# A change to a kernel

A Trainium2 kernel in raw Bass. Each change is traced through the code before it is run; then its result is given, and at the end why.

## The inputs

From the reference program:

~~~python
D_MODEL = 1024
BATCH = 1
SEQ = 128
DEPTH = 2
DEC_BATCH = 1
DEC_SEQ = 512
PAST_LEN = 128
GRID_W = 64
N_HEADS = 8
HEAD_K = 128
HEAD_V = 128
HK = N_HEADS * HEAD_K
HV = N_HEADS * HEAD_V
QKV_W = 2 * HK + HV
N_PROJ = QKV_W + HV + 4 * N_HEADS
CONV_K = 5
CHUNK = 64
POOL_WINDOWS = (2, 4, 8, 16)
N_POOL_GROUPS = 4
GC = D_MODEL // N_POOL_GROUPS
D_FF = 2816
N_EXPERTS = 8
TOP_K = 2
D_FF_E = 1408
N_DN = (DEPTH + 1) // 2
N_POOL = DEPTH // 2
N_DENSE = (DEPTH + 1) // 2
N_MOE = DEPTH // 2
ALPHA = (2.0 * DEPTH) ** 0.25
BETA_INIT = (8.0 * DEPTH) ** -0.25
EPS = 1e-6
kernel_name = 'hybrid_deltanet_pool_dit_step'
_drawn_inputs = setup_inputs
def setup_inputs(seed: int = 0) -> dict:
    key = jax.random.key(seed)
    ks = jax.random.split(key, 32)
    f32 = jnp.float32
    def nrm(k, shape, s):
        return jax.random.normal(k, shape, f32) * s
    dt = jnp.exp(jax.random.uniform(ks[12], (N_DN, 2, N_HEADS), f32, math.log(1e-3), math.log(1e-1)))
    return {
        'x_prompt': nrm(ks[0], (BATCH, SEQ, D_MODEL), 1.0),
        'x_sample': nrm(ks[1], (DEC_BATCH, DEC_SEQ, D_MODEL), 1.0),
        'state_dn': nrm(ks[2], (DEC_BATCH, N_DN, 2, N_HEADS, HEAD_K, HEAD_V), 0.1),
        'c': nrm(ks[3], (DEC_BATCH, D_MODEL), 1.0),
        'c_ctx': nrm(ks[4], (D_MODEL,), 1.0),
        'ada_w': nrm(ks[5], (DEPTH, D_MODEL, 6 * D_MODEL), 0.5 * D_MODEL ** -0.5),
        'ada_b': nrm(ks[6], (DEPTH, 6 * D_MODEL), 0.02),
        'ln_g': 1.0 + nrm(ks[7], (DEPTH, 2, D_MODEL), 0.02),
        'ln_b': nrm(ks[8], (DEPTH, 2, D_MODEL), 0.02),
        'dn_w_in': nrm(ks[9], (N_DN, D_MODEL, N_PROJ), D_MODEL ** -0.5),
        'dn_conv': nrm(ks[10], (N_DN, CONV_K, QKV_W), CONV_K ** -0.5),
        'dn_a_log': jnp.log(jax.random.uniform(ks[11], (N_DN, 2, N_HEADS), f32, 1.0, 16.0)),
        'dn_dt_bias': dt + jnp.log(-jnp.expm1(-dt)),
        'dn_norm_g': 1.0 + nrm(ks[13], (N_DN, HEAD_V), 0.02),
        'dn_w_out': nrm(ks[14], (N_DN, HV, D_MODEL), HV ** -0.5 * BETA_INIT),
        'pool_w': nrm(ks[15], (N_POOL, N_POOL_GROUPS, GC, GC), GC ** -0.5 * BETA_INIT),
        'pool_b': nrm(ks[16], (N_POOL, D_MODEL), 0.02),
        'pool_scale': 1.0 + nrm(ks[17], (N_POOL, D_MODEL), 0.02),
        'ffn_w_gu': nrm(ks[18], (N_DENSE, D_MODEL, 2 * D_FF), D_MODEL ** -0.5),
        'ffn_w_down': nrm(ks[19], (N_DENSE, D_FF, D_MODEL), D_FF ** -0.5 * BETA_INIT),
        'moe_router': nrm(ks[20], (N_MOE, D_MODEL, N_EXPERTS), D_MODEL ** -0.5),
        'moe_w_gu': nrm(ks[21], (N_MOE, N_EXPERTS, D_MODEL, 2 * D_FF_E), D_MODEL ** -0.5),
        'moe_w_down': nrm(ks[22], (N_MOE, N_EXPERTS, D_FF_E, D_MODEL), D_FF_E ** -0.5 * BETA_INIT),
    }
def setup_inputs(seed=0):
    import zlib
    import numpy as np
    out = dict(_drawn_inputs(seed))
    spreads = {}
    factors = {'state_dn': 8.0, 'dn_norm_g': 8.0, 'pool_b': 8.0, 'pool_scale': 8.0}
    for name, (base, spread) in spreads.items():
        noise = np.random.default_rng([zlib.crc32(name.encode()), seed]).standard_normal(out[name].shape)
        drawn = base * np.exp(spread * noise) if base else spread * noise
        out[name] = __import__('jax').numpy.asarray(drawn.astype(out[name].dtype))
    for name, factor in factors.items():
        out[name] = (out[name] * factor).astype(out[name].dtype)
    return out
~~~

## The kernel

This version passes the check below. Parts that the changes do not touch are left out, as marked.

~~~python
from contextlib import ExitStack
import numpy as np
import concourse.bass as bass
from concourse import mybir
F32 = mybir.dt.float32
F32R = mybir.dt.float32r
I32 = mybir.dt.int32
U32 = mybir.dt.uint32
ALU = mybir.AluOpType
ACT = mybir.ActivationFunctionType
AX = mybir.AxisListType
P = 128
D = 1024
KD = D // P
T = 5
NT = T * P
H = 8
# ... lines 18 to 20 left out
WINDOWS = (2, 4, 8, 16)
ALPHA = (2.0 * 2) ** 0.25
EPS = 1e-6
RING = 3
# ... lines 25 to 32 left out
ORDER = (1, 0, 2, 3)
PROJ = (5, 7)
UNITS = 8
# ... lines 36 to 39 left out
IDENT, LT, ONES = range(3)
POOL = 3
N_CONST = POOL + 2 * len(WINDOWS)
LE, GE, GT = range(N_CONST, N_CONST + 3)
LEVEL = GT + 1
HB = P // 2
IDC = LEVEL + LEVELS - 1
N_ALL = IDC + 1
def shape_constants():
# ... lines 49 to 65 left out
    for kind, seg in enumerate((P, GRID_W)):
        for g, w in enumerate(WINDOWS):
            for t in range(P):
                base = t // seg * seg
                lo, hi = max(t - w // 2, base), min(t - w // 2 + w, base + seg)
# ... lines 71 to 73 left out
class Ring:
    def __init__(self):
        self.base = 0
    def slot(self, k):
        return (self.base + k) % RING
    def loaded(self, k, i=0, per=0):
        return 32 * ((self.base + k) // RING + 1) + i * (32 * (per // RING))
# ... lines 81 to 95 left out
def backbone(nc, A, out_prompt, out_sample, out_state, mod_dram, xs_dram, ys_dram, xpark, combo_dram):
    with ExitStack() as ctx:
        def sb(name, shape, dt=F32):
            return ctx.enter_context(nc.sbuf_tensor(name, shape, dt))
        def sem(name):
            return ctx.enter_context(nc.semaphore(name))
        ctx_all = ctx
        ctx = ExitStack()
# ... lines 104 to 108 left out
        ctx = ctx_all
        cm = sb("cm", [P, N_CONST, P])
        x = sb("x", [P, T, D])
        ctx = ExitStack()
        wring_lo = sb("wring_lo", [P, RING, 4, 512], F32R)
        ctx.close()
# ... lines 115 to 121 stand in the diff
        wab = sb("wab", [P, KD, 32])
        rw = sb("rw", [P, KD, 8])
        dtb = sb("dtb", [P, 16])
        alog = sb("alog", [P, 16])
        ngcol = sb("ngcol", [P, 1])
        gates5 = sb("gates5", [P, 12, T, 16])
        ss = sb("ss", [P, 8, T])
        mhalf = sb("mhalf", [P, T])
        lnst = sb("lnst", [P, T, 2, 6])
        lnmv = sb("lnmv", [P, T, 2])
        rstd = sb("rstd", [P, 2, T])
        ln0_raw = sb("ln0_raw", [P, 6, KD])
        ln0_combo = sb("ln0_combo", [P, 4, KD])
        ctx = ExitStack()
        late_mod = sb("late_mod", [P, 2, 512])
        ctx.close()
        ctx = ctx_all
        rt = sb("rt", [P, 12, T, 8])
        before = sb("before", [P, 3, T, 12])
        cnt = sb("cnt", [P, 4, 24])
# ... lines 142 to 146 left out
        zeros = sb("zeros", [P, 256])
        ctx = ExitStack()
        cmd = sb("cmd", [P, N_ALL - N_CONST, P])
# ... lines 150 to 152 left out
        xh = sb("xh", [P, KD, NT], F32R)
        xl = sb("xl", [P, KD, NT], F32R)
        cv = sb("cv", [P, 4, 644])
        big = sb("big", [P, H * NT + 2 * NT])
# ... lines 157 to 162 stand in the diff
        sb("below_span_low", [P, 3864])
        span_low = sb("span_low", [P, 2, NT], F32R)
# ... lines 165 to 167 left out
        ctx = ExitStack()
# ... lines 169 to 177 left out
        ctx = ExitStack()
# ... lines 179 to 183 left out
        ctx = ExitStack()
# ... lines 185 to 202 left out
        ctx = ExitStack()
# ... lines 204 to 213 left out
        ctx = ctx_all
        xs_stage = x
        def carve(buf, off, n, **dims):
            ap = buf[:, off:off + n]
            if not dims:
                return ap
# ... lines 220 to 225 stand in the diff
        offd = carve(spare, 0, 2 * NC, d=2, t=NC)
        vt = carve(spare, 640, 2 * NC, d=2, t=NC)
        inv = carve(spare, 1280, 2 * NC, d=2, t=NC)
# ... lines 229 to 237 left out
        xT = carve(scratch, 1944, KD * NT, k=KD, t=NT)
# ... lines 239 to 260 left out
        def mod_acc(g):
            return oT[:, MOD_HOME[g], 0:512] if g < 4 else late_mod[:, g - 4, :]
# ... lines 263 to 266 left out
        def chunk_hi(q):
            return odd_chunk_hi if q % 2 else even_chunk_hi
        def chunk_of(buf, q):
            return buf[:, (KD + q) % RING, 0:2, :].rearrange("p a (b n) -> p (a b) n", n=P)
# ... lines 271 to 274 left out
        PP = [ctx.enter_context(nc.psum_tensor(f"pp{i}", [P, 1024], F32)) for i in range(4)]
        def bank(i):
            return PP[i // 2][:, 512 * (i % 2):512 * (i % 2) + 512]
        names = """consts_in x_in small_in once_ps cond_ready ada_ps ada_sb bias_in mod_out mod_zero
# ... lines 279 to 282 left out
            s_upd sp_ready state_in state_out sqo_done sso_done rno_step og_step ogT_ps oT_ready res_ps res_step
            ln_step ln_rstd poolT_ps poolT_sb pool_ps route_step route_act final_out pool_const
# ... lines 285 to 291 stand in the diff
        F = [{n: sem(f"{n}{l}") for n in ("gu_ps", "sil_done", "h_done", "hT_ps", "hTh_ready", "hTl_ready",
                                          "down_ps", "half_done", "y_copied", "y_out", "xs_in", "xsT_ps",
                                          "xTh_ready", "xTl_ready") if l or n not in ("xs_in", "y_out")} for l in range(2)]
        slot_split = [sem(f"slot_split_{half}") for half in ("first", "second")]
# ... lines 296 to 304 left out
        ident = cm[:, IDENT, :]
# ... lines 306 to 316 left out
        AB0, SPA, SPB, G_, BETA, EG, EK, EL, EKB, TMP, MINUS_EG, T2 = range(12)
        LB, G_LOW = AB0, T2
# ... lines 319 to 341 left out
        def _(sp):
            ring = Ring()
# ... lines 344 to 349 stand in the diff
                if n:
                    return [(dst[:, 0:n, :], src[:, 0:n, :]), (dst[:, n:2 * n, :], src[:, n:2 * n, :])]
                return [(dst[:, :, 0:w], src[:, :, 0:w]), (dst[:, :, w:2 * w], src[:, :, w:2 * w])]
            def fill(k, parts, i=0, per=0, l=None):
                if l is None:
                    sp.wait_ge(S["slot_free"], ring.freed(k, i, per))
                if l == 0 and i == 0 and k < RING:
                    sp.wait_ge(S["slot_free"], ring.freed(k))
                elif l and isinstance(i, int) and i == 0 and 0 < k < RING:
                    sp.wait_ge(S["slot_free"], 2 * (ring_of[0].base + k) + 2 * RING)
                for half, pieces in enumerate(parts(ring.slot(k))):
                    if l is not None:
# ... lines 362 to 384 stand in the diff
                    dst = chunk_of(wring, q)
                    return [quarters(dst[:, 4 * a:4 * a + 4, :], A["dn_w_in"][hd + KD * c][:, 4 * a:4 * a + 4, :])
                            for a in range(2)]
                fill(q, parts)
            def ada_loads(lo, hi):
                for i in range(lo, hi):
                    layer, c0 = MOD_GROUPS[1 + i // 16]
                    k, half = i // 2 % KD, i % 2
                    if i >= RING:
                        sp.wait_ge(S["ada_ps"], 1 + (i - RING) // 2 + 1)
                    sp.dma_start(ada_buf(i), A["ada_w"][layer][k * P:(k + 1) * P, c0 + 1024 * half:c0 + 1024 * half + 1024]
                                 .rearrange("p (b n) -> p b n", b=2)).then_inc(ada_in[i % RING], 16)
            out_ring = Ring()
            out_ring.base = KD + CHUNKS * H
            def out_load(k, half, n, h):
                s = out_ring.slot(k)
                for dst, src in quarters(wring[:, s, 2 * half:2 * half + 2, :],
                                         A["dn_w_out"][0].rearrange("(k p) n -> p k n", p=P)[:, h:h + 2, 512 * n:512 * n + 512]):
                    sp.dma_start(dst, src).then_inc(slot_loaded[s][half], 16)
            def out_skip(k, half):
# ... lines 405 to 412 stand in the diff
            for hd in range(H):
                for b, ahead in enumerate((2, 3, None, 4, 5)):
                    i = 2 * (BURSTS * hd + b) + RING
# ... lines 416 to 419 left out
                    elif ahead and q < CHUNKS * H + RING:
                        k = q - CHUNKS * H
                        sp.wait_ge(S["slot_free"], 2 * (KD + CHUNKS * H + k + 1))
                        out_load(k, 0, 0, 2 * k)
            sp.wait_ge(S["ada_ps"], 1 + BURSTS * H)
# ... lines 425 to 445 left out
            def expert_fill(l, e, k, gu_w, down_w):
                if k < 12:
                    j, a = k // 2, k % 2
                    w = 512 if j < 5 else 256
                    def parts(s):
                        src = [gu_w[4 * j + 2 * a + b] if j < 5 else gu_w[20 + a][:, 512 * b:512 * b + 512] for b in range(2)]
# ... lines 452 to 533 left out
            for k in range(2):
                for split in slot_split:
                    sp.wait_ge(split, k + 1 + 18 * 8 + 36)
                for half in slot_loaded[ring.slot(k)]:
                    sp.sem_inc(half, 32)
# ... lines 539 to 547 left out
        def _(pe):
            ring = Ring()
            pe.sem_inc(S["slot_free"], 2 * RING)
            def slot(k, i=0, per=0):
                for half in slot_loaded[ring.slot(k)]:
# ... lines 553 to 597 stand in the diff
                return slice(HB * t, HB * t + HB)
# ... lines 599 to 602 left out
            def project(h, lo, hi):
                for i in range(lo, hi):
                    pos, k = i // UNITS, i % UNITS
                    b0, b1 = proj_banks(h, pos)
                    q = CHUNKS * h + pos
                    if k == 0:
                        if pos == 0:
                            pe.wait_ge(S["chunk_low_pool"], h + 1)
                        else:
                            pe.wait_ge(S["chunk_low_dve"], 3 * h + pos)
                        if pos == 0 and h:
                            pe.wait_ge(S["ex_ready"], 2 * h)
# ... lines 615 to 621 stand in the diff
                                           start=(k == 0 and n == 0), stop=(k == KD - 1 and n == 2))
                            if k == 0 and (pos or h == 1) and n == 0 and side == 0:
                                mm.then_inc(S["slot_free"], 2)
                    if k == KD - 1:
                        mm.then_inc(S["q_k_v_ps"], 1)
            def mod_burst(b):
                k, out = b % KD, bank(1 + 2 * (b % 2))
                for i in (2 * b, 2 * b + 1):
                    pe.wait_ge(ada_in[i % RING], 16 * (i // RING + 1))
                if b >= 2:
                    pe.wait_ge(S["ada_sb"], b)
# ... lines 633 to 865 left out
            def scan(h):
# ... lines 867 to 911 left out
                solve(h, 4)
# ... lines 913 to 920 stand in the diff
            for kind, (mf, mb) in enumerate(((LE, GE), (GT, LT), (ONES, ONES))):
                pe.matmul(cum[:, kind, :, 0:8], cmat(mf), gf, start=True, stop=True)
                mm = pe.matmul(cum[:, kind, :, 8:16], cmat(mb), gb, start=True, stop=True)
            mm.then_inc(S["once_ps"], 1)
# ... lines 925 to 962 left out
            pe.sem_inc(S["slot_free"], 4)
# ... lines 964 to 975 left out
            pe.sem_inc(S["slot_free"], 4)
# ... lines 977 to 1175 left out
            pe.sem_inc(S["slot_free"], 4)
# ... lines 1177 to 1211 left out
        def _(pool):
# ... lines 1213 to 1264 left out
            def k_decayed(h, d):
# ... lines 1266 to 1268 left out
                elif d == 0:
                    pool.wait_ge(S["gate_step"], 12)
                pool.tensor_tensor(per_tile(kdec(d)), per_tile(kn), col_bc(gcol(EKB, d, h)), ALU.mult)\
# ... lines 1272 to 1278 stand in the diff
            gate_masks(0)
            k_scale(0)
            chunk_low(CHUNKS)
# ... lines 1282 to 1377 left out
        def _(act):
            act.sem_inc(S["oT_ready"], 1)
            act.sem_inc(S["state_out"], 1)
            for l in range(2):
                for n in ("hTh_ready", "xTh_ready", "y_copied"):
                    act.sem_inc(F[l][n], 1)
            act.sem_inc(F[1]["y_out"], 1)
            act.wait_ge(S["once_ps"], 1)
            act.wait_ge(S["mod_zero"], 2)
            act.activation(cs[:, :, 0:2], PP[3][:, 0:16].rearrange("p (r k) -> p k r", r=2), ACT.Silu)\
                .then_inc(S["cond_ready"], 1)
            def load_bias(g):
                layer, c0 = MOD_GROUPS[g]
                for r in range(2):
                    act.dma_start(mod_rows(g, r), A["ada_b"][layer][c0:c0 + 2048].rearrange("(j n) -> j n", n=512))\
                        .then_inc(S["bias_in"], 16)
            def store_mod(g):
                layer, c0 = MOD_GROUPS[g]
                act.wait_ge(S["ada_sb"], 1 + last_burst(g))
                for r in range(2):
# ... lines 1398 to 1440 stand in the diff
                    act.wait_ge(S["conv_step"], 15 * (h - 1) + 5 * (pos + 1))
                else:
                    act.wait_ge(S["pool_const"], 2)
# ... lines 1444 to 1447 left out
                act.activation(cbuf[:, c, 6 + HALF:6 + NT], bank(b1)[:, 0:HALF], ACT.Copy).then_inc(S["conv_in"], 1)
            def z_silu(h, side):
# ... lines 1450 to 1455 left out
                src = bank(3) if h else bank(side)
# ... lines 1457 to 1547 left out
            def scan(h):
# ... lines 1549 to 1588 left out
                if h + 2 < H:
                    chunk_high(CHUNKS * (h + 2) + 1)
# ... lines 1591 to 1601 stand in the diff
            k_squares(0)
            conv_silu(0, 1)
            act.wait_ge(S["gate_step"], 11)
# ... lines 1605 to 1763 left out
            for t in range(T):
# ... lines 1765 to 1767 left out
                act.activation(pT[:, t % 2, :], PP[t % 2][:, :], ACT.Copy).then_inc(S["poolT_sb"], 1)
            def first_high(k, s):
                act.wait_ge(slot_loaded[ring_of[1].slot(k)][s], ring_of[1].loaded(k))
# ... lines 1771 to 1774 left out
            for t in range(T):
                if t == 3:
                    first_high(1, 0)
                    first_high(1, 1)
# ... lines 1779 to 1789 stand in the diff
            ffn(1)
# ... lines 1791 to 1796 left out
            for t in range(T):
                for i in range(2):
                    act.activation(gate_diag[:, t, i, :], ident, ACT.Copy, scale=gates2[:, i, t:t + 1]).then_inc(S["end_act"], 1)
            for t in range(T):
                square_sum(t)
        @block.vector
# ... lines 1803 to 1855 stand in the diff
            bc16 = lambda a: a.rearrange("p (o h) -> p o h", o=1).to_broadcast([P, T, 16])
            gstep(dve.tensor_tensor(gates5[:, T2, :, :], abv[:, :, 0:16], bc16(dtb[:, :]), ALU.add))
            gstep(dve.scalar_tensor_tensor(gates5[:, SPA, :, :], gates5[:, T2, :, :], -1.0, gates5[:, T2, :, :], ALU.mult, ALU.max))
            dve.wait_ge(S["gate_act"], 4)
# ... lines 1860 to 1866 left out
            dve.wait_ge(S["gate_act"], 5)
            gstep(dve.tensor_scalar(gates5[:, LB, :, :], gates5[:, LB, :, :], -1.0, None, ALU.mult))
            def conv(h, pos, lo, hi):
                c = ORDER[pos]
                a = cv_of(c, h)
                for j in range(lo, hi):
                    wcol = convw[:, j, h + 8 * c:h + 8 * c + 1]
                    if j == 0:
# ... lines 1875 to 1880 left out
                        ins = dve.tensor_scalar(a, cbuf[:, c, 0:644], wcol, None, ALU.mult)
                    else:
                        dve.wait_ge(S["conv_step"], 15 * h + (5 * pos + j))
                        ins = dve.scalar_tensor_tensor(a, cbuf[:, c, j:j + 644], wcol, a, ALU.mult, ALU.add)
# ... lines 1885 to 2024 left out
            def scan(h):
# ... lines 2026 to 2097 left out
                if nx:
                    a_blocks(h + 1, 1)
# ... lines 2100 to 2108 stand in the diff
            dve.wait_ge(S["gate_act"], 6)
            gstep(dve.tensor_tensor(gates5[:, EKB, :, :], gates5[:, BETA, :, :], gates5[:, EK, :, :], ALU.mult))
            gstep(dve.tensor_scalar(gates5[:, MINUS_EG, :, :], gates5[:, EG, :, :], -1.0, None, ALU.mult))
# ... lines 2112 to 2119 left out
            res_n = [0]
            def rstep(ins):
# ... lines 2122 to 2128 stand in the diff
                dve.wait_ge(S["res_ps"], T * n + t + 1)
                v = rstep(dve.tensor_tensor(tmp, bank(out_bank(n, t)), g1_rows[1 if t else 0][:, cols], ALU.mult))
# ... lines 2131 to 2133 left out
                dve.bn_stats(lnst[:, t, n, :], x[:, t, cols]).then_inc(S["ln_step"], 1)
            def h_row(t):
# ... lines 2136 to 2141 left out
                dve.scalar_tensor_tensor(h, x[:, t, :], lnmv[:, t, 0:1], sc2[:, r, :], ALU.subtract, ALU.mult).then_inc(S["h_tiles"], 1)
# ... lines 2143 to 2151 left out
            def add_y(e, a, t):
                b = t if a == 0 or t > 1 else 5 + t
                i = (2 * e + a) * T + t
                cols = slice(512 * a, 512 * a + 512)
# ... lines 2156 to 2328 left out
                dve.scalar_tensor_tensor(xt, xt, lnmv[:, t, 0:1], ag_row, ALU.subtract, ALU.mult).then_inc(S["x2_step"], 1)
                dve.wait_ge(S["x2_step"], 2 * t + 1)
                dve.wait_ge(S["pool_ps"], t + 1)
                dve.scalar_tensor_tensor(xt, xt, rstd[:, 1, t:t + 1], PP[2 + t % 2][:, :], ALU.mult, ALU.add).then_inc(S["x2_step"], 1)
# ... lines 2333 to 2362 left out
            def rts(ins):
                step[0] += 1
                ins.then_inc(S["route_step"], 1)
# ... lines 2366 to 2368 left out
            c8 = lambda a: a.to_broadcast([P, T, 8])
            w8 = slice(4, 12)
            for k in range(2):
# ... lines 2372 to 2378 stand in the diff
            rts(dve.tensor_tensor(rt[:, E_, :, :], lg, c8(rt[:, SUM, :, 0:1]), ALU.subtract))
            dve.wait_ge(S["route_act"], 1)
# ... lines 2381 to 2384 left out
            dve.wait_ge(S["pool_const"], 4)
# ... lines 2386 to 2402 left out
            rts(dve.tensor_tensor(rt[:, SEL, :, :], rt[:, TOP, :, :], rt[:, SECOND, :, :], ALU.add))
            rsync()
# ... lines 2405 to 2411 stand in the diff
            over = flat[:, 320:360].rearrange("p (e i) -> p e i", e=8)
# ... lines 2413 to 2463 left out
                dve.scalar_tensor_tensor(xt, xt, lnmv[:, t, 0:1], norm_row(0), ALU.subtract, ALU.mult).then_inc(S["x2_step"], 1)
                dve.wait_ge(S["x2_step"], 2 * T + 2 * t + 1)
                dve.scalar_tensor_tensor(xt, xt, rstd[:, 1, t:t + 1], norm_row(1), ALU.mult, ALU.add).then_inc(S["x2_step"], 1)
# ... lines 2467 to 2496 left out
_INS = ["x_prompt", "x_sample", "state_dn", "c", "c_ctx", "ada_w", "ada_b", "ln_g", "ln_b", "dn_w_in", "dn_conv",
        "dn_a_log", "dn_dt_bias", "dn_norm_g", "dn_w_out", "pool_w", "pool_b", "pool_scale", "ffn_w_gu",
        "ffn_w_down", "moe_router", "moe_w_gu", "moe_w_down"]
def kernel(**inputs):
    import numpy as _np
    import concourse.bacc as _bacc
    from concourse.bass_utils import run_bass_kernel_spmd as _run
# ... lines 2504 to 2516 stand in the diff
    A["consts"] = nc.dram_tensor("in_consts", arrays["in_consts"].shape, F32, kind="ExternalInput").ap()
    outs = [nc.dram_tensor(n, s, F32, kind="ExternalOutput").ap()
            for n, s in (("y_prompt", (1, P, D)), ("y_sample", (1, 4 * P, D)), ("new_state", (1, 1, 2, H, P, P)))]
    scratch = [nc.dram_tensor(n, s, F32, kind="Internal").ap()
# ... lines 2521 to 2525 left out
~~~

## The check

Each version is built for the chip and then run in the instruction-level simulator with its race detector on. The run must end, and the outputs must be finite and agree with the reference within bounds. A version can fail by a data race, a semaphore race, a deadlock, NaN or inf, wrong values, a read of memory that it has not written, or a refusal by the build. The simulator fills memory that was never written with NaN and refuses most reads of bytes that still belong to an earlier tile.

## Change 1, to the kernel above

~~~diff
--- before.py
+++ after.py
@@ -115,7 +115,7 @@
         ctx = ctx_all
         wring = sb("wring", [P, RING, 4, 512])
         modcol = sb("modcol", [P, 2, 2, KD])
-        condr = sb("condr", [16, P])
+        condr = sb("condr", [32, P])
         cs = sb("cs", [P, KD, 32])
         convr = sb("convr", [120, P])
         convw = sb("convw", [P, 5, 24])
@@ -157,6 +157,10 @@
         scratch = sb("scratch", [P, 15388])
         strict_mask = sb("strict_mask", [P, 2, P], F32R)
         g_high = sb("g_high", [P, T, 16], F32R)
+        ctx.close()
+        ctx = ExitStack()
+        sb("below_first_low", [P, (N_ALL - N_CONST) * P + 6 * P + 2 * KD * NT + 4 * 644])
+        first_low = sb("first_low", [P, KD, P], F32R)
         ctx.close()
         ctx = ExitStack()
         sb("below_scratch", [P, (N_ALL - N_CONST) * P + 6 * P + 2 * KD * NT + 4 * 644 + H * NT + 2 * NT])
@@ -220,6 +224,9 @@
             names = " ".join(dims)
             return ap.rearrange(f"p ({names}) -> p {names}", **dims)
         oT = carve(big, 0, H * NT, h=H, t=NT)
+        first_chunk = carve(big, 0, KD * P, k=KD, c=P)
+        first_rows_sb = carve(big, 2 * NT, 512, i=2, c=256)
+        pick_rows, first_bias = cnt[:, 0, 0:2], cnt[:, 1, 0:16].rearrange("p (w k) -> p w k", w=2)
         kn, rhs = carve(big, H * NT, NT), carve(big, H * NT + NT, 2 * P, d=2, t=P)
         NC = T * HB
         spare = x[:, :, :].rearrange("p t d -> p (t d)")
@@ -285,7 +292,7 @@
             xt_upper xs_zero slot_hi hrow_ready xs_scattered x_parked x_back hcol_ps hcol_ready tbl_ready y_in
             end_rows end_act end_res end_out g1_in ln0_rows_in g2_in ln0_in h_tiles
             ln0_x ffn_res ksum raw_in combo_step mid_rows_in gs_in pool_bias_in h2_rows_in
-            a2_in pw_scaled x2_step """.split()
+            a2_in pw_scaled x2_step first_ps first_sb """.split()
         S = {n: sem(n) for n in names}
         slot_loaded = [[sem(f"slot_loaded{i}_{half}") for half in ("first", "second")] for i in range(RING)]
         ada_in = [sem(f"ada_in{i}") for i in range(RING)]
@@ -344,6 +351,7 @@
             sp.dma_start(cm[:, 0:POOL, :], A["consts"][:, 0:POOL, :]).then_inc(S["consts_in"], 16)
             sp.dma_start(condr[0:8, :], A["c_ctx"].rearrange("(k p) -> k p", p=P)).then_inc(S["small_in"], 16)
             sp.dma_start(condr[8:16, :], A["c"][0].rearrange("(k p) -> k p", p=P)).then_inc(S["small_in"], 16)
+            sp.dma_start(condr[16:32, :], A["ada_b"][0][0:2 * D].rearrange("(k p) -> k p", p=P)).then_inc(S["small_in"], 16)
             sp.dma_start(convr[:, :], A["dn_conv"][0].rearrange("j (c p) -> (j c) p", p=P)).then_inc(S["small_in"], 16)
             def quarters(dst, src):
                 n, w = dst.shape[1] // 2, dst.shape[2] // 2
@@ -362,23 +370,18 @@
                         sp.wait_ge(slot_split[half], k + 1 + i * per + 36 * l)
                     for dst, src in pieces:
                         sp.dma_start(dst, src).then_inc(slot_loaded[ring.slot(k)][half], 16)
-            def rows2048(k):
+            def first_columns(k):
                 def parts(s):
-                    return [quarters(wring[:, s, 2 * a:2 * a + 2, :],
-                                     A["ada_w"][0][k * P:(k + 1) * P, 1024 * a:1024 * a + 1024].rearrange("p (b n) -> p b n", b=2))
-                            for a in range(2)]
+                    src = A["ada_first"][k].rearrange("p (a n) -> p a n", a=4)
+                    return [quarters(wring[:, s, 2 * a:2 * a + 2, :], src[:, 2 * a:2 * a + 2, :]) for a in range(2)]
                 return parts
             sp.dma_start(x[:, 0, :], A["x_prompt"][0]).then_inc(S["x_in"], 16)
             sp.dma_start(x[:, 1:T, :], A["x_sample"][0].rearrange("(t p) d -> p t d", p=P)).then_inc(S["x_in"], 16)
+            sp.dma_start(first_chunk, A["dn_w_in"][KD * ORDER[0]]).then_inc(S["x_in"], 16)
+            sp.dma_start(wab[:, :, :], A["dn_w_ab"]).then_inc(S["x_in"], 16)
             for k in range(KD):
-                fill(k, rows2048(k))
+                fill(k, first_columns(k))
             ring.base += KD
-            sp.dma_start(cmd[:, :, :], A["consts"][:, N_CONST:, :]).then_inc(S["consts_in"], 16)
-            sp.dma_start(wab[:, :, :], A["dn_w_ab"]).then_inc(S["small_in"], 16)
-            sp.dma_start(rw[:, :, :], A["moe_router"][0].rearrange("(k p) n -> p k n", p=P)).then_inc(S["small_in"], 16)
-            sp.dma_start(dtb[:, :], A["dn_dt_bias"][0].rearrange("d h -> (d h)").partition_broadcast(P)).then_inc(S["small_in"], 16)
-            sp.dma_start(alog[:, :], A["dn_a_log"][0].rearrange("d h -> (d h)").partition_broadcast(P)).then_inc(S["small_in"], 16)
-            sp.dma_start(ngcol[:, :], A["dn_norm_g"][0].rearrange("(p o) -> p o", o=1)).then_inc(S["small_in"], 16)
             def chunk_fill(q):
                 hd, c = q // CHUNKS, ORDER[q % CHUNKS]
                 def parts(s):
@@ -405,8 +408,13 @@
                 s = out_ring.slot(k)
                 sp.wait_ge(slot_loaded[s][half], out_ring.loaded(k - RING))
                 sp.sem_inc(slot_loaded[s][half], 32)
-            for q in range(RING):
-                chunk_fill(q)
+            chunk_fill(1)
+            sp.dma_start(cmd[:, :, :], A["consts"][:, N_CONST:, :]).then_inc(S["consts_in"], 16)
+            sp.dma_start(rw[:, :, :], A["moe_router"][0].rearrange("(k p) n -> p k n", p=P)).then_inc(S["small_in"], 16)
+            sp.dma_start(dtb[:, :], A["dn_dt_bias"][0].rearrange("d h -> (d h)").partition_broadcast(P)).then_inc(S["small_in"], 16)
+            sp.dma_start(alog[:, :], A["dn_a_log"][0].rearrange("d h -> (d h)").partition_broadcast(P)).then_inc(S["small_in"], 16)
+            sp.dma_start(ngcol[:, :], A["dn_norm_g"][0].rearrange("(p o) -> p o", o=1)).then_inc(S["small_in"], 16)
+            chunk_fill(2)
             ada_loads(0, RING)
             for q in range(RING, 2 + CHUNKS):
                 chunk_fill(q)
@@ -553,45 +561,46 @@
                     pe.wait_ge(half, ring.loaded(k, i, per))
                 return ring.slot(k)
             pe.wait_ge(S["consts_in"], 16)
-            pe.wait_ge(S["small_in"], 48)
-            pe.transpose(PP[3][:, 0:16], condr[:, :], ident[0:16, 0:16]).then_inc(S["once_ps"], 1)
+            pe.wait_ge(S["small_in"], 64)
+            pe.transpose(PP[3][:, 0:32], condr[:, :], ident[0:32, 0:32]).then_inc(S["once_ps"], 1)
             pe.transpose(PP[3][:, 512:632], convr[:, :], ident[0:120, 0:120]).then_inc(S["once_ps"], 1)
-            def transpose_x(lo, hi):
-                for t in range(lo, hi):
-                    if t >= 4:
-                        pe.wait_ge(S["xt_ready"], t - 3)
-                        pe.wait_ge(S["xt_upper"], t - 3)
-                    for k in range(KD):
-                        mm = pe.transpose(PP[t % 4][:, k * P:(k + 1) * P], x[:, t, k * P:(k + 1) * P], ident)
-                    mm.then_inc(S["xt_ps"], 1)
-            pe.wait_ge(S["x_in"], 32)
-            transpose_x(0, 3)
-            pe.wait_ge(S["cond_ready"], 1)
-            for k in range(KD):
-                s = slot(k)
-                for j in range(4):
-                    mm = pe.matmul(bank(6)[32 * j:32 * j + 32, :], cs[:, k, :], wring[:, s, j, :],
-                                   start=(k == 0), stop=(k == KD - 1))
-                mm.then_inc(S["slot_free" if k < KD - 1 else "ada_ps"], 2 if k < KD - 1 else 1)
-            pe.wait_ge(S["ada_ps"], 1)
-            pe.sem_inc(S["slot_free"], 2)
-            ring.base += KD
-            pe.wait_ge(S["mod_zero"], 1)
-            pe.wait_ge(S["ada_sb"], 1)
-            for c in range(4):
-                mm = pe.transpose(bank(7)[:, c * P:(c + 1) * P], mod_acc(0)[:, c * P:(c + 1) * P], ident)
-            mm.then_inc(S["once_ps"], 1)
-            pe.wait_ge(S["modcol_ready"], 1)
-            transpose_x(3, T)
-            pe.wait_ge(S["consts_in"], 32)
-            pe.wait_ge(S["small_in"], 16 * 8)
+            pe.wait_ge(S["x_in"], 64)
             for t in range(T):
-                pe.wait_ge(S["xt_ready"], max(t + 1, 2))
-                pe.wait_ge(S["xt_upper"], max(t + 1, 2))
+                if t >= 2:
+                    pe.wait_ge(S["xt_ready"], t - 1)
+                    pe.wait_ge(S["xt_upper"], t - 1)
                 for k in range(KD):
+                    mm = pe.transpose(PP[t % 2][:, k * P:(k + 1) * P], x[:, t, k * P:(k + 1) * P], ident)
+                mm.then_inc(S["xt_ps"], 1)
+            def first_strips(c):
+                w = wring[:, ring.slot(c), :, :].rearrange("p a (b n) -> p (a b) n", n=256)
+                if c >= 2:
+                    pe.wait_ge(S["first_sb"], c - 1)
+                for i in range(2):
+                    pe.wait_ge(slot_loaded[ring.slot(c)][i], ring.loaded(c))
+                    for j in range(4):
+                        mm = pe.matmul(bank(4)[32 * j:32 * j + 32, 256 * (c % 2):256 * (c % 2) + 256], cs[:, 4 * i + j, :],
+                                       w[:, 4 * i + j, :], start=(i == 0), stop=(i == 1))
+                mm.then_inc(S["first_ps"], 1)
+            def first_columns(c):
+                pe.wait_ge(S["first_sb"], c + 1)
+                pe.sem_inc(S["slot_free"], 2)
+                for w in range(2):
+                    mm = pe.matmul(bank(6)[:, 64 + 4 * c + 2 * w:66 + 4 * c + 2 * w], first_rows_sb[:, c % 2, w * P:(w + 1) * P],
+                                   pick_rows, start=True, stop=True)
+                mm.then_inc(S["once_ps"], 1)
+            def gate_columns(k):
+                if k == 0:
+                    pe.wait_ge(S["xt_ready"], T)
+                    pe.wait_ge(S["xt_upper"], T)
+                    pe.wait_ge(S["pool_const"], 3)
+                    pe.matmul(bank(2)[:, 0:32 * T], ident, zeros[:, 0:32 * T], start=True, stop=False)
+                pe.wait_ge(S["xt_upper"], T + k + 1)
+                for t in range(T):
                     mm = pe.matmul(bank(2)[:, 32 * t:32 * t + 32], xT[:, k, t * P:(t + 1) * P], wab[:, k, :],
-                                   start=(k == 0), stop=(k == KD - 1))
-            mm.then_inc(S["once_ps"], 2)
+                                   start=False, stop=(k == KD - 1))
+                if k == KD - 1:
+                    mm.then_inc(S["once_ps"], 1)
             def tiles(j):
                 return slice(j * P, (j + 1) * P)
             def blk(t):
@@ -615,7 +624,9 @@
                             pe.wait_ge(S["v_ready"], h)
                         elif pos:
                             pe.wait_ge(S["conv_in"], 3 * h + pos)
-                    hi, lo = chunk_hi(q)[:, k, :], chunk_of(wring_lo, q)[:, k, :]
+                    if q == 0:
+                        pe.wait_ge(S["xl_ready"], k + 1)
+                    hi, lo = chunk_hi(q)[:, k, :], chunk_of(wring_lo, q)[:, k, :] if q else first_low[:, k, :]
                     for n, (w, xs) in enumerate(((hi, xh), (hi, xl), (lo, xh))):
                         for side, b in enumerate((b0, b1)):
                             mm = pe.matmul(bank(b)[:, 0:HALF], w, xs[:, k, HALF * side:HALF * (side + 1)],
@@ -913,8 +924,25 @@
                 early(11, 12)
                 z_side(h + 1, 1, 6, 8)
                 adds(h, 4)
-            pe.wait_ge(S["xl_ready"], T)
-            project(0, 0, 3 * UNITS)
+            pe.wait_ge(S["cond_ready"], 1)
+            pe.wait_ge(S["mod_zero"], 3)
+            for c in range(KD):
+                first_strips(c)
+                if c == 5:
+                    for half in slot_loaded[ring.slot(c)]:
+                        pe.sem_inc(half, 32)
+                if c >= 2:
+                    project(0, c - 2, c - 1)
+                first_columns(c)
+                if c == KD - 1:
+                    pe.sem_inc(S["ada_ps"], 1)
+                if c >= 2:
+                    gate_columns(c - 2)
+            ring.base += KD
+            for k in range(KD - 2, KD):
+                project(0, k, k + 1)
+                gate_columns(k)
+            project(0, UNITS, 3 * UNITS)
             pe.wait_ge(S["gate_step"], 6)
             gf, gb = gates5[:, G_, :, 0:8], gates5[:, G_, :, 8:16]
             cum = bank(6)[:, 0:240].rearrange("p (s t h) -> p s t h", s=3, h=16)
@@ -1272,7 +1300,8 @@
                     .then_inc(S["kdec_ready"], 1)
             def chunk_low(q):
                 pool.wait_ge(S["chunk_high"], q + 1)
-                pool.tensor_tensor(chunk_of(wring_lo, q), chunk_of(wring, q), chunk_hi(q)[:, :, :].bitcast(F32), ALU.subtract)\
+                low, whole = (chunk_of(wring_lo, q), chunk_of(wring, q)) if q else (first_low[:, :, :], first_chunk)
+                pool.tensor_tensor(low, whole, chunk_hi(q)[:, :, :].bitcast(F32), ALU.subtract)\
                     .then_inc(S["chunk_low_pool"], 1)
             chunk_low(0)
             pool.wait_ge(S["gate_step"], 10)
@@ -1398,43 +1427,37 @@
                     act.dma_start(mod_dram[layer, r, c0:c0 + 2048].rearrange("(j n) -> j n", n=512), mod_rows(g, r))\
                         .then_inc(S["mod_out"], 16)
             act.wait_ge(S["mod_zero"], 3)
-            for g in range(6):
+            for g in range(1, 6):
                 load_bias(g)
-            def x_high(t):
-                act.wait_ge(S["xt_ready"], t + 1)
-                act.wait_ge(S["xt_upper"], t + 1)
-                act.activation(xh[:, :, t * P:(t + 1) * P], xT[:, :, t * P:(t + 1) * P], ACT.Copy).then_inc(S["xh_ready"], 1)
             def chunk_high(q):
                 s, n = (KD + q) % RING, (KD + q) // RING + 1
-                for half in slot_loaded[s]:
-                    act.wait_ge(half, 32 * n)
+                if q:
+                    for half in slot_loaded[s]:
+                        act.wait_ge(half, 32 * n)
+                else:
+                    act.wait_ge(S["x_in"], 64)
                 if q >= 2:
                     act.wait_ge(S["slot_free"], 2 * RING + 2 * (KD + q - 1))
-                act.activation(chunk_hi(q)[:, :, :], chunk_of(wring, q), ACT.Copy).then_inc(S["chunk_high"], 1)
-            act.wait_ge(S["modcol_ready"], 1)
+                act.activation(chunk_hi(q)[:, :, :], chunk_of(wring, q) if q else first_chunk, ACT.Copy).then_inc(S["chunk_high"], 1)
             for t in range(T):
-                r = 1 if t else 0
                 act.wait_ge(S["xt_ps"], t + 1)
-                for k in range(KD // 2, KD):
-                    ins = act.activation(xT[:, k, t * P:(t + 1) * P], PP[t % 4][:, k * P:(k + 1) * P], ACT.Identity,
+                act.activation(xT[:, KD // 2:KD, t * P:(t + 1) * P], PP[t % 2][:, 512:1024].rearrange("p (k t) -> p k t", t=P),
+                               ACT.Copy).then_inc(S["xt_upper"], 1)
+            chunk_high(0)
+            act.wait_ge(S["xt_ready"], T)
+            act.wait_ge(S["xt_upper"], T)
+            for k in range(KD):
+                act.wait_ge(S["modcol_ready"], k + 1)
+                for r, cols in enumerate((slice(0, P), slice(P, NT))):
+                    ins = act.activation(xT[:, k, cols], xT[:, k, cols], ACT.Identity,
                                          scale=modcol[:, 1, r, k:k + 1], bias=modcol[:, 0, r, k:k + 1])
                 ins.then_inc(S["xt_upper"], 1)
-                if t:
-                    x_high(t - 1)
-            x_high(T - 1)
-            chunk_high(0)
+                act.wait_ge(S["xt_upper"], T + k + 1)
+                act.activation(xh[:, k, :], xT[:, k, :], ACT.Copy).then_inc(S["xh_ready"], 1)
             chunk_high(1)
             act.wait_ge(S["consts_in"], 32)
             for i, m in enumerate((LT, GT)):
                 act.activation(strict_mask[:, i, :], cmat(m), ACT.Copy)
-            act.wait_ge(S["gate_step"], 3)
-            act.activation(gates5[:, SPA, :, :], gates5[:, SPA, :, :], ACT.Exp, scale=-1.0).then_inc(S["gate_act"], 1)
-            act.activation(gates5[:, TMP, :, :], gates5[:, AB0, :, :], ACT.Exp, scale=-1.0).then_inc(S["gate_act"], 1)
-            act.activation(alog[:, :], alog[:, :], ACT.Exp).then_inc(S["gate_act"], 1)
-            act.wait_ge(S["gate_act"], 1)
-            act.activation(gates5[:, SPB, :, :], gates5[:, SPA, :, :], ACT.Ln, bias=1.0).then_inc(S["gate_act"], 1)
-            act.wait_ge(S["gate_step"], 7)
-            act.activation(gates5[:, LB, :, :], gates5[:, TMP, :, :], ACT.Ln).then_inc(S["gate_act"], 1)
             def conv_input(h, pos):
                 act.wait_ge(S["q_k_v_ps"], CHUNKS * h + pos + 1)
                 if h:
@@ -1591,11 +1614,19 @@
                 out_square(h)
             conv_input(0, 0)
             chunk_high(2)
+            act.wait_ge(S["gate_step"], 3)
+            act.activation(gates5[:, SPA, :, :], gates5[:, SPA, :, :], ACT.Exp, scale=-1.0).then_inc(S["gate_act"], 1)
+            act.activation(gates5[:, TMP, :, :], gates5[:, AB0, :, :], ACT.Exp, scale=-1.0).then_inc(S["gate_act"], 1)
+            act.activation(alog[:, :], alog[:, :], ACT.Exp).then_inc(S["gate_act"], 1)
+            act.wait_ge(S["gate_act"], 1)
+            act.activation(gates5[:, SPB, :, :], gates5[:, SPA, :, :], ACT.Ln, bias=1.0).then_inc(S["gate_act"], 1)
+            act.wait_ge(S["gate_step"], 7)
+            act.activation(gates5[:, LB, :, :], gates5[:, TMP, :, :], ACT.Ln).then_inc(S["gate_act"], 1)
             conv_input(0, 1)
             chunk_high(3)
             conv_silu(0, 0)
             conv_input(0, 2)
-            act.wait_ge(S["once_ps"], 6)
+            act.wait_ge(S["once_ps"], 12)
             cum = bank(6)[:, 0:240].rearrange("p (s q) -> p s q", s=3)
             act.activation(gates5[:, EG:EG + 3, :, :].rearrange("p s t h -> p s (t h)"), cum, ACT.Exp)\
                 .then_inc(S["gate_act"], 1)
@@ -1779,11 +1810,11 @@
                 act.wait_ge(S["hcol_ps"], t + 1)
                 act.activation(hcol[:, :, t * P:(t + 1) * P], PP[t % 2][:, :].rearrange("p (k t) -> p k t", k=KD), ACT.Copy)\
                     .then_inc(S["hcol_ready"], 1)
-            act.wait_ge(S["once_ps"], 6 + T - 1)
+            act.wait_ge(S["once_ps"], 12 + T - 1)
             act.activation(lgT[:, 0:512], PP[3][0:8, 0:512], ACT.Copy).then_inc(S["hcol_ready"], 1)
             act.wait_ge(S["hcol_ps"], T + 1)
             act.activation(iota, bank(4)[:, 0:P], ACT.Copy).then_inc(S["hcol_ready"], 1)
-            act.wait_ge(S["once_ps"], 6 + T)
+            act.wait_ge(S["once_ps"], 12 + T)
             act.activation(lgT[:, 512:NT], PP[3][0:8, 512:NT], ACT.Copy).then_inc(S["hcol_ready"], 1)
             act.wait_ge(S["route_step"], 2)
             act.activation(rt[:, 0, :, :], rt[:, 0, :, :], ACT.Exp).then_inc(S["route_act"], 1)
@@ -1803,53 +1834,52 @@
         def _(dve):
             dve.wait_ge(S["once_ps"], 2)
             dve.tensor_copy(convw[:, :, :].rearrange("p j c -> p (j c)"), PP[3][:, 512:632]).then_inc(S["mod_zero"], 1)
+            dve.memset(cs[:, :, :], 0.0).then_inc(S["mod_zero"], 1)
+            for w in range(2):
+                dve.tensor_scalar(first_bias[:, w, :], PP[3][:, 16 + KD * w:16 + KD * w + KD], float(w), None, ALU.add)
+            dve.tensor_reduce(pick_rows, ident.rearrange("p (s r) -> p r s", s=4)[:, 0:2, :], AX.X, ALU.add)
+            dve.memset(late_mod[:, :, :], 0.0)
+            dve.memset(oT[:, 5:8, 0:512], 0.0).then_inc(S["mod_zero"], 1)
             dve.memset(xinv[:, :, :, :], 0.0)
-            dve.memset(cs[:, :, :], 0.0).then_inc(S["mod_zero"], 1)
-            dve.memset(late_mod[:, :, :], 0.0)
-            dve.memset(oT[:, 3:8, 0:512], 0.0).then_inc(S["mod_zero"], 1)
             for l in range(2):
                 for n in ("hTl_ready", "xTl_ready"):
                     dve.sem_inc(F[l][n], 1)
             dve.sem_inc(slot_split[0], RING)
             def add_mod(b, out):
                 dve.wait_ge(S["ada_ps"], b + 1)
-                g = 0 if b == 0 else 1 + (b - 1) // KD
-                dve.wait_ge(S["bias_in"], 32 * 6)
-                if b:
-                    dve.wait_ge(S["ada_sb"], b)
+                g = 1 + (b - 1) // KD
+                dve.wait_ge(S["bias_in"], 32 * 5)
+                dve.wait_ge(S["ada_sb"], b)
                 dve.tensor_tensor(mod_acc(g), mod_acc(g), out, ALU.add).then_inc(S["ada_sb"], 1)
+            for t in range(T):
+                dve.wait_ge(S["xt_ps"], t + 1)
+                dve.tensor_copy(xT[:, 0:KD // 2, t * P:(t + 1) * P], PP[t % 2][:, 0:512].rearrange("p (k t) -> p k t", t=P))\
+                    .then_inc(S["xt_ready"], 1)
             dve.wait_ge(S["mod_zero"], 3)
-            add_mod(0, bank(6))
-            dve.wait_ge(S["once_ps"], 3)
-            mc = bank(7).rearrange("p (c j q) -> p q j c", c=4, q=32)
-            for w in range(2):
-                for r in range(2):
-                    ins = dve.tensor_scalar(modcol[:, w, r, :].rearrange("p (j c) -> p j c", j=2), mc[:, r, 2 * w:2 * w + 2, :],
-                                            float(w), None, ALU.add)
-            ins.then_inc(S["modcol_ready"], 1)
-            dve.wait_ge(S["modcol_ready"], 1)
-            for t in range(T):
-                r = 1 if t else 0
-                dve.wait_ge(S["xt_ps"], t + 1)
-                for k in range(KD // 2):
-                    last = dve.tensor_scalar(xT[:, k, t * P:(t + 1) * P], PP[t % 4][:, k * P:(k + 1) * P],
-                                             modcol[:, 1, r, k:k + 1], modcol[:, 0, r, k:k + 1], ALU.mult, ALU.add)
-                last.then_inc(S["xt_ready"], 1)
+            dve.sem_inc(S["ada_sb"], 1)
+            def x_low(k):
+                dve.wait_ge(S["xh_ready"], k + 1)
+                dve.tensor_tensor(xl[:, k, :], xT[:, k, :], xh[:, k, :].bitcast(F32), ALU.subtract).then_inc(S["xl_ready"], 1)
+            for c in range(KD):
+                dve.wait_ge(S["first_ps"], c + 1)
+                dve.tensor_copy(first_rows_sb[:, c % 2, :], bank(4)[:, 256 * (c % 2):256 * (c % 2) + 256]).then_inc(S["first_sb"], 1)
+                dve.wait_ge(S["once_ps"], 2 + c + 1)
+                dve.tensor_tensor(modcol[:, :, :, c], bank(6)[:, 64 + 4 * c:68 + 4 * c].rearrange("p (w r) -> p w r", w=2),
+                                  first_bias[:, :, c:c + 1].to_broadcast([P, 2, 2]), ALU.add).then_inc(S["modcol_ready"], 1)
+                if c:
+                    x_low(c - 1)
+            x_low(KD - 1)
             def chunk_low(q):
                 dve.wait_ge(S["chunk_high"], q + 1)
                 dve.tensor_tensor(chunk_of(wring_lo, q), chunk_of(wring, q), chunk_hi(q)[:, :, :].bitcast(F32), ALU.subtract)\
                     .then_inc(S["chunk_low_dve"], 1)
-            for t in range(T):
-                cols = slice(t * P, (t + 1) * P)
-                dve.wait_ge(S["xh_ready"], t + 1)
-                dve.tensor_tensor(xl[:, :, cols], xT[:, :, cols], xh[:, :, cols].bitcast(F32), ALU.subtract).then_inc(S["xl_ready"], 1)
             chunk_low(1)
             step = [0]
             def gstep(ins):
                 step[0] += 1
                 ins.then_inc(S["gate_step"], 1)
                 dve.wait_ge(S["gate_step"], step[0])
-            dve.wait_ge(S["once_ps"], 5)
+            dve.wait_ge(S["once_ps"], 11)
             abv = bank(2)[:, 0:160].rearrange("p (t w) -> p t w", t=T)
             gstep(dve.tensor_copy(gates5[:, AB0, :, :], abv[:, :, 16:32]))
             dve.wait_ge(S["small_in"], 16 * 8)
@@ -2100,9 +2130,10 @@
                 right_sides(4)
                 outputs(4)
                 assert done[0] == 18
+            chunk_low(2)
             for part in range(2):
                 conv(0, part, 0, 5)
-                chunk_low(part + 2)
+            chunk_low(3)
             k_sums(0)
             k_normal(0)
             conv(0, 2, 0, 5)
@@ -2122,7 +2153,7 @@
                 res_n[0] += 1
                 ins.then_inc(S["res_step"], 1)
                 return res_n[0]
-            dve.wait_ge(S["x_in"], 64)
+            dve.wait_ge(S["x_in"], 96)
             def residual0(n, t):
                 cols = slice(512 * n, 512 * n + 512)
                 tmp = res1 if t % 2 else res0
@@ -2372,7 +2403,7 @@
                 dve.wait_ge(S["slot_hi"], hi_count(1, 2 * k))
                 dve.tensor_tensor(wlo[:, 2 * k, :, :], wring[:, ring_of[1].slot(k), 0:2, :],
                                   whi[:, 2 * k, :, :].bitcast(F32), ALU.subtract).then_inc(slot_split[0], 1)
-            dve.wait_ge(S["once_ps"], 7 + T)
+            dve.wait_ge(S["once_ps"], 13 + T)
             lg = bank(5)[:, 0:40].rearrange("p (t e) -> p t e", t=T)
             rts(dve.tensor_reduce(rt[:, SUM, :, 0:1], lg, AX.X, ALU.max))
             rsync()
@@ -2405,7 +2436,7 @@
             assert step[0] <= ROUTE_SEL, step[0]
             dve.sem_inc(S["route_step"], ROUTE_SEL - step[0])
             step[0] = ROUTE_SEL
-            dve.wait_ge(S["once_ps"], 8 + T)
+            dve.wait_ge(S["once_ps"], 14 + T)
             dve.wait_ge(S["pool_const"], 4)
             rank = bank(5)[:, 0:40].rearrange("p (t e) -> p t e", t=T)
             upto = tiles_before[:, 2, 4:4 + T, :]
@@ -2504,13 +2535,14 @@
     nc = _bacc.Bacc("TRN2", target_bir_lowering=False, num_devices=1)
     arrays, A = {}, {}
     laid = {name: _np.asarray(inputs[name]) for name in _INS}
+    laid["ada_first"] = laid["ada_w"][0][:, 0:2 * D].reshape(KD, P, 2, KD, P).transpose(3, 1, 0, 2, 4).reshape(KD, P, 2 * D)
     w_in = laid["dn_w_in"][0].reshape(KD, P, -1)
     laid["dn_w_in"] = w_in[:, :, 0:4 * D].reshape(KD, P, 4 * KD, P).transpose(2, 1, 0, 3)
     laid["dn_w_ab"] = w_in[:, :, 4 * D:].transpose(1, 0, 2)
     ffn_gu = laid["ffn_w_gu"][0].reshape(D, 2, 2, FE).transpose(2, 0, 1, 3)
     laid["ffn_w_gu"], laid["ffn_w_down"] = by_slots(ffn_gu, laid["ffn_w_down"][0].reshape(2, FE, D))
     laid["moe_w_gu"], laid["moe_w_down"] = by_slots(laid["moe_w_gu"][0], laid["moe_w_down"][0])
-    for name in _INS + ["dn_w_ab"]:
+    for name in _INS + ["dn_w_ab", "ada_first"]:
         arrays[f"in_{name}"] = _np.ascontiguousarray(laid[name])
         A[name] = nc.dram_tensor(f"in_{name}", arrays[f"in_{name}"].shape, F32, kind="ExternalInput").ap()
     arrays["in_consts"] = shape_constants()
~~~

### Trace

1. The diff, hunk by hunk.
 - `condr` grows to 32 rows; `first_low` is laid over the start of `big`.
 - New carves: `first_chunk` (`big` 0:1024), `first_rows_sb` (`big` 1280:1792), `pick_rows` and `first_bias` inside `cnt`.
 - New semaphores `first_ps`, `first_sb`.
 - SP: one more `small_in` load; `first_chunk` and `wab` on `x_in`; `ada_first` through the ring; chunk 0 is no longer filled.
 - PE: transposes use PP[0:2]; strips in bank 4, column sums in bank 6, gate columns in bank 2, projection of chunk 0 interleaved.
 - Pool: `chunk_low(0)` uses `first_low`.
 - ACT: `load_bias` for g 1..5, xT scaling per k, gate activations moved.
 - DVE: new preamble, `modcol` per column, `x_low` per k, `chunk_low` moved.
 - Shifted `once_ps` and `x_in` counts; host layout of `ada_first`.

2. Load counts. `small_in`: four loads make 64 for PE, then rw, dtb, alog, ngcol make 128 = `16 * 8`. Those four are issued after fills that need PE's later `slot_free`, so they cannot help meet the wait for 64. `x_in` has four loads = 64, and the residual's 64 becomes 96. Counts agree.

3. Ring. Fill n appears to need n+1 units of 2 on `slot_free`, matching the printed `2 * (KD + CHUNKS * H + k + 1)`. PE gives 3 units first and one per `first_columns(c)`. Chunk 1 (index 9) needs c=6, chunk 2 needs c=7. Skipped index 8 is slot 2: loads 2 and 5 bring it to 64, `pe.sem_inc(half, 32)` at c=5 makes 96 after both waits for 64, and index 11 then reaches 128, which is ACT's `32 * n` with n = 11//3+1 = 4. Closed by that increment.

4. Could PE and DVE meet in bank 4, where two column halves alternate? `first_columns(c)` waits `first_sb` c+1 before `first_strips(c+1)` is issued, so the copy of c has finished before the next strips write. For c=0, 1 and 7 this holds. In bank 6, column c+1 is written after `first_sb` c+2, which follows the DVE read of column c on the DVE queue. Both are ordered.

5. Deadlock in the interleave? At c=2, `project(0, 0, 1)` needs `xl_ready` 1; DVE does `x_low(0)` at its c=1, needing `once_ps` 4, posted by `first_columns(1)`. At c=7, k=5 needs `x_low(5)`, done at DVE c=6. The last two, k=6 and 7, follow `first_columns(7)`. `chunk_low_pool` 1 needs only `chunk_high(0)`, which ACT issues before the modcol loop. `once_ps`: 2+8+1 = 11, cum makes 12. No cycle. PE's `pool_const` 3 rests on Pool lines left out.

6. Removed `pe.wait_ge(S["consts_in"], 32)`: cum reads LE, GE, GT from `cmd`. ACT waits `consts_in` 32 before the masks, hence before its gate activations; DVE waits `gate_act` 4 before step 6; PE waits `gate_step` 6. That chain closes it.

7. Arithmetic of the column sums. `ada_first` is (c, p, k, w, col); viewing a slot with n=256 gives index k, and strip j adds k=j and j+4. `pick_rows` sums ident over s, giving 1 where p % 32 == r, so the matmul adds four strips of row r. The bias sits at PP[3] columns 16+8w+k, with 1 added for w=1. Correct provided `pick_rows` and `first_bias` survive until they are read.

8. Do they survive? `late_mod = sb("late_mod", [P, 2, 512])` is allocated in a temporary stack that closes at once; then `rt`, `before`, `cnt` are allocated. This is the same overlay device as `wring_lo` over `wring`. Offsets in words from that point: `rt` 12·5·8 = 480, `before` 3·5·12 = 180, so `cnt` begins near 660 and ends near 756. `late_mod` spans 0..1024, so `cnt` lies within `late_mod[:, 1, :]`, from about column 148 on. Small alignment padding would not move it out.

9. Consequences on DVE. The order is `dve.tensor_scalar(first_bias...)`, `dve.tensor_reduce(pick_rows, ...)`, then `dve.memset(late_mod[:, :, :], 0.0)`. The memset covers both new names, with no reader in between. So `pick_rows` and `first_bias` become zero, and `modcol` would be zero apart from later bias bytes.

10. Consequences across engines. After `act.wait_ge(S["mod_zero"], 3)` ACT issues `load_bias(g)` for g in 1..5. For g=5, `mod_acc` is `late_mod[:, 1, :]`, and the rows get 512 columns each, crossing `cnt`. The exact rows in `mod_rows` are left out, but the bias must land in the accumulator. PE reads `pick_rows` on all 128 partitions in `first_columns(0)` after `mod_zero` 3, `cond_ready` and `first_sb` 1. DVE reads `first_bias` after `once_ps`. Only `add_mod` waits on `bias_in`, and that comes later. Is any of these reads ordered against the DMA's writes? ACT issues the DMAs after `cond_ready`, and no printed wait of PE or DVE before those reads concerns their completion. The write and the reads are unordered on the same bytes.

11. A second unordered pair. ACT's Silu reads `PP[3][:, 0:16]` (bank 6) once `mod_zero` is 2. DVE raises that value with the cs memset and next reads `PP[3][:, 16 + KD * w:...]`, also bank 6. Nothing separates them. The Trainium skill's PSUM page says two engines on one bank and quadrant collide even when both only read. Previously DVE read bank 7 here.

12. Remaining places. Chunk 0's in-place subtraction in `first_low` follows `chunk_high`. `first_rows_sb` is overwritten at c+2 only after `once_ps` 3+c. `first_bias` and DVE's later reads have the `mod_zero` 3 wait between them. The memset is now `oT[:, 5:8]`; whether MOD_HOME for g 1..3 stays within it is on lines left out.

13. Weighing. The overlay of `cnt` by `late_mod` is present on every schedule. It yields wrong modulation by the memset, and before any comparison of outputs it yields unordered DMA writes against PE and DVE reads; the bank 6 reads add another conflict. With the race detector on, the race should be met ahead of the wrong values. The forecast is a data race, with wrong values second.

Verdict before the run: it fails with a data race (chance of passing: 4 in 100).

### Result

The version failed with a data race.

~~~text
RaceCondition: Single-core race (core 0)
WRITE(late_mod) without proper synchronization with prior op WRITE(cnt) which is DVE instruction #3, but this WRITE is only synchronized with DVE instructions through #0.
Prior Instruction I-19864 : DVE TensorScalarPtr out=[dt.float32@cnt_set+24:[[96, 128], [1, 8]]] in=[dt.float32@pp3_set+16:[[1024, 128], [1, 8]], 0] op0=AluOpType.add reverse0=False op1=AluOpType.bypass reverse1=False apply_transpose=False is_tensor_scalar_addr=False is_scalar_tensor_tensor=False is_tensor_tensor_scan=False negate_second_output=False 
Current Instruction I-19867 : DVE Memset out=[dt.float32@late_mod_set:[[1024, 128], [1, 1024]]] mode=Const constant=0 
~~~

## Why change 1 failed

Another version passed the same check. Against the failing version (the hunks that bear on the fault; 3 others are left out):

~~~diff
--- before.py
+++ after.py
@@ -226,7 +226,8 @@
         oT = carve(big, 0, H * NT, h=H, t=NT)
         first_chunk = carve(big, 0, KD * P, k=KD, c=P)
         first_rows_sb = carve(big, 2 * NT, 512, i=2, c=256)
-        pick_rows, first_bias = cnt[:, 0, 0:2], cnt[:, 1, 0:16].rearrange("p (w k) -> p w k", w=2)
+        pick_rows = rstd[:, 0, 0:2]
+        first_bias = lnst.rearrange("p t a b -> p (t a b)")[:, 0:2 * KD].rearrange("p (w k) -> p w k", w=2)
         kn, rhs = carve(big, H * NT, NT), carve(big, H * NT + NT, 2 * P, d=2, t=P)
         NC = T * HB
         spare = x[:, :, :].rearrange("p t d -> p (t d)")
@@ -1835,6 +1839,7 @@
             dve.wait_ge(S["once_ps"], 2)
             dve.tensor_copy(convw[:, :, :].rearrange("p j c -> p (j c)"), PP[3][:, 512:632]).then_inc(S["mod_zero"], 1)
             dve.memset(cs[:, :, :], 0.0).then_inc(S["mod_zero"], 1)
+            dve.wait_ge(S["cond_ready"], 1)
             for w in range(2):
                 dve.tensor_scalar(first_bias[:, w, :], PP[3][:, 16 + KD * w:16 + KD * w + KD], float(w), None, ALU.add)
             dve.tensor_reduce(pick_rows, ident.rearrange("p (s r) -> p r s", s=4)[:, 0:2, :], AX.X, ALU.add)
~~~

`late_mod` sits in a stack that closes at once, so `rt`, `before` and `cnt` are allocated over its bytes. `cnt` starts about 480 + 180 = 660 words in and ends near 756, inside the 1024 words of `late_mod`. The change puts `pick_rows` and `first_bias` into `cnt` while `late_mod` is live as an accumulator.

On DVE, `dve.tensor_scalar(first_bias[:, w, :], ...)` (I-19864, writing `cnt_set+24`, eight words) is followed by `dve.memset(late_mod[:, :, :], 0.0)` (I-19867) over all 1024. The bytes overlap and no wait lies between; the message says the memset is synchronized with DVE only through #0, the prior write being #3. That missing order is the reported race, the rule coming from the message.

Hunk 1 moves both names to `rstd` and `lnst`, which are allocated before `late_mod`'s temporary stack and so outside its bytes. That removes the overlap itself, a cure and not a silenced check.

A chip could be harmed: if the two writes fell in queue order, the memset destroys the bias and the selector. In addition `load_bias(5)` targets `mod_acc(5)`, `late_mod[:, 1, :]`, with no printed wait ordering it against the reads.

The trace in hindsight. The forecast was right. Steps 8 and 9 found the overlap and the exact memset. Step 13 places the race in "unordered DMA writes against PE and DVE reads"; the reported pair is two DVE writes, the `tensor_scalar` and the memset, which step 9 took as ordered ("So `pick_rows` and `first_bias` become zero").



Step 11's bank 6 read pair is ordered in the passing version, which adds `dve.wait_ge(S["cond_ready"], 1)`; no run shows it failing. Step 5's `pool_const` and step 12's `MOD_HOME` rested on left-out lines; the two hunks shown touch neither, and the 3 left out are not printed.

To carry over. When a change parks temporaries in an existing buffer, work out which other names share its bytes through closed allocation stacks, and list every write to those names, memsets and DMAs included, between the new write and its last read.
